# A change to a kernel

A Trainium2 kernel in raw Bass. Each change is traced through the code before it is run; then its result is given, and at the end why.

## The inputs

From the reference program:

~~~python
D_MODEL = 1024
BATCH = 1
SEQ = 256
DEPTH = 1
HGRN_EXPAND = 128
HGRN_WIDTH = D_MODEL
HGRN_HEADS = HGRN_WIDTH // HGRN_EXPAND
HGRN_HEAD_V = HGRN_WIDTH // HGRN_HEADS
HGRN_CHUNK = 16
POOL_WINDOWS = (2, 4, 8, 16)
POOL_GROUPS = len(POOL_WINDOWS)
POOL_WIDTH = D_MODEL
POOL_GROUP_DIM = POOL_WIDTH // POOL_GROUPS
D_FF = 4 * D_MODEL
IN_COLS = 4 * HGRN_WIDTH + POOL_WIDTH + 2 * D_MODEL
DEEPNORM_ALPHA = (2.0 * DEPTH) ** 0.25
DEEPNORM_BETA = (8.0 * DEPTH) ** -0.25
LN_EPS = 1e-5
RMS_EPS = 1e-6
N_MEM = 256
EPS = 1e-6
NEG = -1e30
ROPE_THETA = 10000.0
MOBA_HEADS = 8
MOBA_HD = 64
MOBA_WIDTH = MOBA_HEADS * MOBA_HD
MOBA_BLOCK = 256
MOBA_TOPK = 3
Q_CHUNK = 128
GMLP_GROUPS = 8
GMLP_GD = 64
GMLP_WIDTH = GMLP_GROUPS * GMLP_GD
GMLP_CHUNK = 128
N_BRANCH = 2
IN_COLS_2 = 3 * MOBA_WIDTH + 2 * GMLP_WIDTH + N_BRANCH * D_MODEL
XA_HEADS = 4
XA_HD = 128
XA_WIDTH = XA_HEADS * XA_HD
PEER_HEADS = 8
PEER_NKEYS = 128
PEER_N = PEER_NKEYS * PEER_NKEYS
PEER_DQ = 256
def setup_inputs(seed=0):
    out = dict(first_inputs(seed))
    for name, value in second_inputs(seed + 1).items():
        if name != "x":
            out[name + "_2"] = value
    return out
def setup_inputs(seed=0):
    import zlib
    import numpy as np
    out = dict(_drawn_inputs(seed))
    spreads = {}
    factors = {'lb_logits': 3.216,
     'hgrn_norm_g': 3.805,
     'norm_mix_g_2': 4.353,
     'gmlp_norm_g_2': 6.915,
     'norm_xa_g_2': 8.0,
     'norm_mem_g_2': 8.0,
     'norm_ffn_g_2': 27.84,
     'final_g_2': 31.91}
    for name, (base, spread) in spreads.items():
        noise = np.random.default_rng([zlib.crc32(name.encode()), seed]).standard_normal(out[name].shape)
        drawn = base * np.exp(spread * noise) if base else spread * noise
        out[name] = __import__('jax').numpy.asarray(drawn.astype(out[name].dtype))
    for name, factor in factors.items():
        out[name] = (out[name] * factor).astype(out[name].dtype)
    return out
~~~

## The kernel

This version passes the check below. Parts that the changes do not touch are left out, as marked.

~~~python
from contextlib import ExitStack
import numpy as np
import concourse.bass as bass
import concourse.mybir as mybir
P = 128
T = 256
MT = T // P
D = 1024
DC = D // P
HEADS = 8
CH = 16
NCH = T // CH
# ... lines 13 to 35 left out
BLOCK, RING, GROUPS = {}, {}, {}
# ... lines 37 to 46 left out
def half_end(b, h=1):
    return 2 * b + h + 1
def group_end(stage, j):
    nb, ng = GROUPS[stage]
    if ng < nb:
        return half_end(BLOCK[stage] + (nb // ng) * (j + 1) - 1)
    per = ng // nb
    return half_end(BLOCK[stage] + j // per, 1 if per == 1 else (j % per) * 2 // per)
SPLIT, _k = {}, 0
for _n, _p in [("x", 2), ("pooled", 4), ("o", 4), ("m", 4), ("mem", 4), ("ln1", 4), ("h", 16),
# ... lines 57 to 61 left out
for _n, _k in [("kT", 4), ("sc", 4), ("sx", 4), ("U", 2 * NPAIR - 2), ("osum", 1), ("obc", 4), ("memT", 4), ("ln1T", 4),
# ... lines 63 to 80 left out
        self.eng, self.sem, self.n, self.dyn = eng, sem, 0, 0
# ... lines 82 to 111 left out
def build(nc, weights, vecs, consts, xT, x, mem, rows, gws, gbs, subkeys, experts, out):
    ctx = ExitStack()
    with ctx:
# ... lines 115 to 124 left out
        def unit(name, u, shape, dt=F32, off=0):
            size = int(np.prod(shape[1:])) * 4
            o = BASE + SMALL + u * UB + off
            assert o + size <= BASE + SMALL + 24 * UB
            return nc.alloc_sbuf_tensor_at(name, shape, dt, offset=o)
        def sem(name):
            return ctx.enter_context(nc.semaphore(name))
        con = small("con", [P, NCON])
        vec = small("vec", [P, NVEC])
        def C(n):
            o, k = CON[n]
            return con[:, o:o + k]
        ident, ones = C("ident"), C("ones")
        raw = [unit(f"raw{s}", s, [P, DC, 256]) for s in range(4)]
        w_lo = [unit(f"w_lo{s}", s, [P, DC, 256], F32R) for s in range(4)]
        w_hi = [unit(f"w_hi{s}", 4 + s, [P, DC, 256], F32R) for s in range(4)]
# ... lines 141 to 147 stand in the diff
        KE = unit("KE", 16, [P, HEADS, T])
        G = unit("G", 17, [P, HEADS, T])
        EG = unit("EG", 18, [P, HEADS, T])
        KI = unit("KI", 19, [P, HEADS, T])
        VN = unit("VN", 10, [P, MT, HEADS, P])
        KE2 = unit("KE2", 18, [P, HEADS, T])
        KN = unit("KN", 17, [P, MT, HEADS, P])
        PT = unit("PT", 20, [P, MT, HEADS, P])
        S = unit("S", 21, [P, 2, HEADS, P])
        SD = unit("SD", 15, [P, HEADS, P])
        OG = unit("OG", 22, [P, HEADS, T])
        PV = unit("PV", 23, [P, DC, T])
        sumA = unit("sumA", 12, [P, DC, T + 16])
        sumB = unit("sumB", 12, [P, 6, T + 16], off=8 * (T + 16) * 4)
        GA = unit("GA", 19, [P, DC, T])
        GB = unit("GB", 16, [P, DC, T])
        SQ = unit("SQ", 20, [P, HEADS, MT, P])
        DG = unit("DG", 17, [P, HEADS * MT, P])
        MB = unit("MB", 14, [P, DC, T])
        AM = unit("AM", 18, [P, 4, 2, T])
        MEM = unit("MEM", 21, [P, MT, D])
        XR = unit("XR", 23, [P, MT, D])
        LNR = unit("LNR", 22, [P, 2, D])
        HT = pair("HT", 14, FF // P, 18)
# ... lines 172 to 177 stand in the diff
        GA2 = unit("GA2", 14, [P, DC, T])
        GB2 = unit("GB2", 15, [P, DC, T])
        QR = unit("QR", 16, [P, 2, 2, T])
        KR = unit("KR", 16, [P, 2, 2, T], off=4096)
        V2 = unit("V2", 17, [P, MT, 512])
        GU = unit("GU", 17, [P, 4, T], off=4096)
        GV = unit("GV", 18, [P, MT, 512])
        WS = unit("WS", 18, [P, 8, P], off=4096)
        R1 = unit("R1", 9, [P, 2, T])
        R2 = unit("R2", 9, [P, 2, T], off=2048)
        AS = unit("AS", 19, [P, 4, 384])
        ATT = unit("ATT", 20, [P, 4, 384])
        AT = pair("AT", 22, 4, 22, 4096)
        GM = pair("GM", 16, 4, 16, 4096)
        GR = unit("GR", 20, [P, 512], off=6144)
        BS = unit("BS", 19, [P, 4, P], off=6144)
        ZB = unit("ZB", 21, [P, 2, 2, MT, P])
        MA = unit("MA", 9, [P, DC, T])
# ... lines 196 to 199 left out
        AXo = pair("AXo", 12, 4, 12, 4096)
        H4 = unit("H4", 10, [P, DC, T])
        PQW = {j: unit(f"PQW{j}", u, [P, DC, 256])
               for j, u in ((2, 14), (3, 15), (4, 7), (5, 4), (6, 9), (7, 13))}
        QP = unit("QP", 20, [P, 2, T], off=6144)
# ... lines 205 to 207 left out
        XO_END = half_end(PQ0 - 1)
# ... lines 209 to 212 left out
        for n, u, j in ((10, 3, 0), (19, 0, 1), (35, 14, 2), (52, 15, 3), (69, 7, 4), (86, 4, 5), (99, 9, 6),
                        (103, 13, 7), (104, 10, 7)):
            OPENED[n] = (u, half_end(PQ0 + j))
# ... lines 216 to 225 left out
        R = {u: unit(f"R{u}", u, [P, 2 * D]) for u in sorted(_uses)}
        eq0 = unit("eq0", 17, [P, 2, 16, 16], off=4096)
# ... lines 228 to 250 left out
        eq = unit("eq", 20, [P, 2, 16, 16], off=4096)
# ... lines 252 to 260 left out
        psum = ctx.enter_context(nc.psum_tensor("ps", [P, 8, 512], F32))
        def bank(r):
            return psum[:, r % 2, :]
        def aux(a):
            return psum[:, 2 + a % 2, :]
        TURNED = ("ln1T", "h2T")
        def norm_turn(m, q):
            return ("h3Ta", q) if m == 0 else (("h3Tb", "h3Tc")[q], 0)
# ... lines 269 to 275 stand in the diff
        def wait_query(eng, j, m):
            if m:
                eng.wait_ge(gemm_done, half_end(PQ0 + j))
            else:
                eng.wait_ge(half_done, 5 + j)
            return bank(RING["pq"] + QUERIES.index((j, m)))[:, 0:T]
        raw_ready = [sem(f"raw_ready{s}") for s in range(4)]
        hi_ready, lo_ready = sem("hi_ready"), sem("lo_ready")
        split_hi, split_lo = sem("split_hi"), sem("split_lo")
        first_in, gemm_done = sem("first_in"), sem("gemm_done")
        drained = [sem(f"drained{s}") for s in range(2)]
# ... lines 287 to 297 left out
        intra_done, o_done, sq_done, o_var, o_std = (
            sem("intra_done"), sem("o_done"), sem("sq_done"), sem("o_var"), sem("o_std"))
        diag_ready, o_ready, pooled_ready, m_ready = (
            sem("diag_ready"), sem("o_ready"), sem("pooled_ready"), sem("m_ready"))
        mem_sq, mem_ms, mem_sd, mem_z = sem("mem_sq"), sem("mem_ms"), sem("mem_sd"), sem("mem_z")
        ln_var, ln_std, ln_z, ln_op = sem("ln_var"), sem("ln_std"), sem("ln_z"), sem("ln_op")
        x_res = sem("x_res")
# ... lines 305 to 310 stand in the diff
            sem("gv_sq"), sem("gv_ms"), sem("gv_sd"), sem("gv_n"), sem("ws_masked"), sem("gm_ready"))
        m2_ready = sem("m2_ready")
        half_done, xn_sq, xn_ms, xn_sd, xn_r, xn_gain, xt_second = (
            sem("half_done"), sem("xn_sq"), sem("xn_ms"), sem("xn_sd"), sem("xn_r"), sem("xn_gain"),
            sem("xt_second"))
        top_v, top_e, idx_ready = sem("top_v"), sem("top_e"), sem("idx_ready")
        row_in = {u: sem(f"row_in{u}") for u in R}
# ... lines 318 to 323 left out
        def group(eng, stage, j):
            eng.wait_ge(gemm_done, group_end(stage, j))
            return bank(RING[stage] + j)
        def drain(ins, stage, j):
            ins.then_inc(drained[(RING[stage] + j) % 2], 1)
        def wait_drained(eng, stage, j):
            r = RING[stage] + j
            eng.wait_ge(drained[r % 2], r // 2 + 2)
        def wide(eng, stage, n):
            eng.wait_ge(gemm_done, half_end(BLOCK[stage] + WBLOCKS[stage] * (n // 2 + 1) - 1))
            return psum[:, 4 + n, :]
# ... lines 335 to 341 left out
        def has_lo(eng, name, j):
            eng.wait_ge(split_lo, SPLIT[name] + j + 1)
# ... lines 344 to 360 left out
        def v3(ap, n):
            return ap.rearrange("p (a b) -> p a b", a=n)
        block = ctx.enter_context(nc.Block())
        @block.sync
        def _(sp):
            def load_x(h):
                sp.dma_start(XF[:, 4 * h:4 * h + 4, :], xT[:, 4 * h:4 * h + 4, :]).then_inc(x_in[h], 16)
            def load(b, s, after=None):
                if after is not None:
                    sp.wait_ge(gemm_done, after)
# ... lines 371 to 375 left out
            half = DC // 2 * 256
# ... lines 377 to 386 left out
            with sp.Fori(0, BLOCK["xq"] // 4) as i:
                for s in range(4):
                    load(i * 4 + (4 + s), s, i * 8 + half_end(s))
# ... lines 390 to 392 left out
            load(BLOCK["xq"] + 1, (BLOCK["xq"] + 1) % 4, half_end(BLOCK["wo2"] + 1))
# ... lines 394 to 396 left out
            for j in range(2):
                load(BLOCK["xo"] + j, (BLOCK["xo"] + j) % 4, half_end(BLOCK["wo2"] + 2 + j))
# ... lines 399 to 411 left out
        def _(pe):
            def take(s, ready):
                pe.wait_ge(lo_ready, ready)
                return w_hi[s], w_lo[s]
            def free_bank(r):
                pe.wait_ge(drained[r % 2], r // 2 + 1)
            def parts(w, op):
                return ((w[0], op[1]), (w[1], op[0]), (w[0], op[0]))
            def across(dst, w, op, ks, first=True, last=True, k0=0):
                for c in range(2):
                    for i in ks:
                        for n, (a, b) in enumerate(parts(w, op)):
                            mm = pe.matmul(dst[:, c * T:(c + 1) * T], a[:, i, c * P:(c + 1) * P],
# ... lines 425 to 427 left out
                                           skip_group_check=True)
                return mm
            def down(dst, w, op, ks, first=True, last=True, k0=0):
                for m in range(MT):
                    for i in ks:
                        for n, (a, b) in enumerate(parts(w, op)):
                            mm = pe.matmul(dst[:, m * 256:(m + 1) * 256],
# ... lines 435 to 437 left out
                                           skip_group_check=True)
                return mm
            def halves_of(kind, dst, s, op, ready, need=None, first=True, last=True, k0=0, mid=None):
                for h in range(2):
                    if mid and h == 1:
                        mid()
                    w = take(s, ready + h)
                    if need:
                        has_lo(pe, *need[h])
                    kind(dst, w, op, range(4 * h, 4 * h + 4), first and h == 0, last and h == 1, k0
                         ).then_inc(gemm_done, 1)
            def one(stage, j, op, kind, need=None, mid=None):
                r, b = RING[stage] + j, BLOCK[stage] + j
                free_bank(r)
                halves_of(kind, bank(r), b % 4, op, half_end(b, 0), need, mid=mid)
            def query(j, m, hs=(0, 1)):
# ... lines 454 to 456 left out
                for h in hs:
# ... lines 458 to 467 left out
                    if m:
                        mm.then_inc(gemm_done, 1)
# ... lines 470 to 481 left out
            def wide_groups(stage, op, name=None, mid=None):
                for g in range(2):
                    if mid and g == 1:
                        mid()
                    for k in range(WBLOCKS[stage]):
                        b = BLOCK[stage] + WBLOCKS[stage] * g + k
                        for h in range(2):
# ... lines 489 to 491 left out
                            for m in range(MT):
                                for i in (2 * h, 2 * h + 1):
                                    for n, (a, o) in enumerate(parts(w, op)):
                                        mm = pe.matmul(
# ... lines 496 to 499 left out
                                            skip_group_check=True)
                            mm.then_inc(gemm_done, 1)
            def first_of(name):
                return ((name, 1), (name, 3))
            def halves(stage, j, op, kind, need=None):
                b = BLOCK[stage] + j
                for h in range(2):
# ... lines 507 to 511 left out
                    kind(bank(r), w, op, range(4 * h, 4 * h + 4), k0=-4 * h).then_inc(gemm_done, 1)
# ... lines 513 to 555 left out
            def intra(q):
# ... lines 557 to 559 left out
                for h in range(4 * q, 4 * q + 4):
                    dst = psum[:, 4 + h // 2, (h % 2) * T:(h % 2 + 1) * T]
                    for m in range(MT):
                        mm = pe.matmul(dst[:, m * P:(m + 1) * P], VN[:, m, h, :], PT[:, m, h, :],
                                       start=(h % 2 == 0 and m == 0), stop=True,
                                       skip_group_check=True)
                mm.then_inc(intra_done, 1)
            def before(c):
# ... lines 568 to 571 left out
                for h in range(HEADS):
                    t0 = (h % 2) * T + c * PAIR
                    mm = pe.matmul(psum[:, 4 + h // 2, t0:t0 + PAIR], S[:, c % 2, h, :],
                                   Q[:, h, c * PAIR:(c + 1) * PAIR], start=False, stop=True,
                                   skip_group_check=True)
# ... lines 577 to 586 left out
            one("pv", 0, opA, across)
            ke_turn(0)
            ke_turn(1)
            one("pv", 1, opA, across)
            ke_turn(2)
            ke_turn(3)
            one("pv", 2, opA, across)
            scores(0)
            scores(1)
            one("pv", 3, opA, across)
            scores(2)
            scores(3)
            one("og", 0, opA, across)
            cross(0)
            cross(1)
            one("og", 1, opA, across)
            cross(2)
            cross(3)
            one("og", 2, opA, across)
# ... lines 606 to 608 left out
            for n in range(1, NPAIR):
                st, j = [("og", 3), ("ga", 0), ("ga", 1), ("ga", 2), ("ga", 3), ("gb", 0),
                         ("gb", 1)][n - 1]
                one(st, j, opA, across, mid=lambda: before(n))
                if n < NPAIR - 1:
                    adds(n)
            one("gb", 2, opA, across)
# ... lines 616 to 623 left out
            one("gb", 3, opA, across, mid=lambda: head_sums(1).then_inc(aux_done, 1))
            def pool_groups(h):
                b = BLOCK["pool"]
                w = take(b % 4, half_end(b, h))
                for g in (2 * h, 2 * h + 1):
                    has_lo(pe, "pooled", g)
                    r = RING["pool"] + g
                    free_bank(r)
                    mm = across(bank(r), w, opB, range(2 * g, 2 * g + 2))
                mm.then_inc(gemm_done, 1)
# ... lines 634 to 644 left out
            one("wa", 0, opC, across, first_of("o"))
            for j in range(1, 4):
                one("wa", j, opC, across)
# ... lines 648 to 650 left out
            def memory_rest():
                to_across("memT", MEM, 2)
                to_across("memT", MEM, 3)
            wide_groups("wo", opA, "m", memory_rest)
            has_lo(pe, "mem", 3)
            one("xka", 0, opB, across)
            pe.wait_ge(ln_z, 1)
# ... lines 658 to 671 stand in the diff
            def turn_mixed():
                pe.wait_ge(rms_z, 2)
                for j in range(4):
                    to_across("h2T", XN, j)
            one("xkb", 0, opB, across, mid=turn_mixed)
            one("q2", 0, opC, across, first_of("h2"))
            one("q2", 1, opC, across)
            for j in range(2):
                one("k2", j, opC, across)
            for j in range(2):
                one("v2", j, opC, down)
            def att_scores(a):
# ... lines 684 to 687 left out
                for part in range(2):
                    for h in range(4):
                        rw = slice(32 * h, 32 * h + 32)
                        dst = psum[:, 4 + h, :]
                        mm = pe.matmul(dst[:, 0:P], QR[rw, a, part, 0:P], KR[rw, a, part, 0:P],
                                       start=(part == 0), stop=(part == 1), skip_group_check=True)
                        mm = pe.matmul(dst[:, P:3 * P], QR[rw, a, part, P:T], KR[rw, a, part, :],
                                       start=False, stop=(part == 1), skip_group_check=True)
                mm.then_inc(quad_done, 1)
            def att_turn(a):
                pe.wait_ge(att_p, a + 1)
                for h in range(4):
                    for n in range(3):
                        mm = pe.transpose(psum[:, 4 + h, n * P:(n + 1) * P],
                                          AS[:, h, n * P:(n + 1) * P], ident)
                mm.then_inc(quad_done, 1)
            def att_values(a):
# ... lines 705 to 708 left out
                for h in range(4):
# ... lines 710 to 712 left out
                    pe.matmul(o, V2[:, 0, vs], ATT[:, h, 0:T], start=True, stop=False,
                              skip_group_check=True)
                    mm = pe.matmul(o[:, P:T], V2[:, 1, vs], ATT[:, h, T:3 * P], start=False,
                                   stop=True, skip_group_check=True)
                mm.then_inc(aux_done, 1)
            def spatial(n):
                dst = free_aux("z", n)
                for c in range(2):
                    for m in range(MT):
                        for half in range(2):
                            g = 2 * (2 * n + c) + half
                            mm = pe.matmul(dst[64 * half:64 * half + 64,
                                               (c * MT + m) * P:(c * MT + m + 1) * P],
                                           GV[:, m, g * 64:(g + 1) * 64], WS[:, g, :],
                                           start=True, stop=True, skip_group_check=True)
                mm.then_inc(aux_done, 1)
            att_scores(0)
            for j in range(2):
                one("gu", j, opC, across)
            att_turn(0)
            one("gv", 0, opC, down)
            att_scores(1)
            one("gv", 1, opC, down)
            att_values(0)
            one("ga2", 0, opC, across)
            one("ga2", 1, opC, across)
            att_turn(1)
            one("ga2", 2, opC, across)
            att_values(1)
            one("ga2", 3, opC, across)
            one("gb2", 0, opC, across)
            one("gb2", 1, opC, across)
# ... lines 745 to 748 left out
            one("gb2", 2, opC, across)
            one("gb2", 3, opC, across)
            for j in range(2):
                halves("ma", j, AT, across, "at")
            for j in range(2):
                halves("gm", j, GM, across, "gm")
            def side_half(stage, op, g, m, k, h):
                nk = WBLOCKS[stage]
                b = BLOCK[stage] + nk * g + k
                w = take(b % 4, half_end(b, h))
                for i in (2 * h, 2 * h + 1):
                    for n, (a, o) in enumerate(parts(w, op)):
                        mm = pe.matmul(psum[:, 4 + 2 * m + g, :], o[:, 4 * k + i, m * P:(m + 1) * P],
# ... lines 762 to 764 left out
                                       skip_group_check=True)
                if m:
                    mm.then_inc(gemm_done, 1)
# ... lines 768 to 773 left out
            def both_sides(stage, op, name):
                nk = WBLOCKS[stage]
                for k in range(nk):
                    b = BLOCK[stage] + k
                    for h in range(2):
                        w = take(b % 4, half_end(b, h))
                        has_lo(pe, name, 2 * k + h)
                        for m in range(MT):
                            for i in (2 * h, 2 * h + 1):
                                for n, (a, o) in enumerate(parts(w, op)):
                                    mm = pe.matmul(psum[:, 4 + 2 * m, :], o[:, 4 * k + i, m * P:(m + 1) * P],
# ... lines 785 to 787 left out
                                                   skip_group_check=True)
                        mm.then_inc(gemm_done, 1)
# ... lines 790 to 796 left out
            def cross_query(m, pieces):
                r = RING["xq"] + m
                for k, h in pieces:
# ... lines 800 to 810 left out
                    if m:
                        mm.then_inc(gemm_done, 1)
# ... lines 813 to 889 left out
            def sums(it, g):
                m = it // 8
                pe.wait_ge(dg_ready, 8 * it + g + 1)
                for k in range(*PICKS[it][g]):
                    rows_ = wait_row(pe, it, k)
                    for n in range(2):
                        mm = pe.matmul(psum[:, 4 + 2 * m + n, :], DIAG[:, k, :],
                                       rows_[:, D + n * 512:D + (n + 1) * 512],
                                       start=(it % 8 == 0 and k == 0), stop=True,
                                       skip_group_check=True)
# ... lines 900 to 932 left out
        def _(act):
            st = Steps(act, act_step)
            def upper(s, in_at, first=False, halves_=(0, 1)):
                for h in halves_:
                    if h or not first:
                        act.wait_ge(raw_ready[s], in_at)
                    else:
                        act.wait_ge(first_in, 16)
                    act.activation(w_hi[s][:, 4 * h:4 * h + 4, :], raw[s][:, 4 * h:4 * h + 4, :],
                                   ACT.Copy).then_inc(hi_ready, 1)
# ... lines 943 to 950 left out
            def evac(stage, j, dst, func, further=True):
                pb = group(act, stage, j)
                drain(act.activation(dst, v3(pb, 2), func), stage, j)
                if further:
                    ahead(BLOCK[stage] + j + 3)
            def hi_of(j, src, op):
                act.activation(two(op, j)[0], src, ACT.Copy).then_inc(split_hi, 1)
            def hi_turned(name, j, op, gain=None):
                pa = batch(act, name, j)
                if gain is None:
                    return act.activation(two(op, j)[0], v3(pa, 2), ACT.Copy).then_inc(split_hi, 1)
                for c in (2 * j, 2 * j + 1):
                    g = vec[:, VEC[gain] + c:VEC[gain] + c + 1]
                    src = pa[:, (c % 2) * T:(c % 2 + 1) * T]
                    ins = act.activation(op[0][:, c, :], src, ACT.Copy, scale=g)
# ... lines 966 to 986 left out
            for j in range(4):
                evac("pv", j, PV[:, 2 * j:2 * j + 2, :], ACT.Copy)
                for n in (2 * j, 2 * j + 1) if j < 2 else ():
                    pa = batch(act, "kT", n)
                    drain_aux(act.activation(KN[:, n // 2, 4 * (n % 2):4 * (n % 2) + 4, :], v3(pa, 4),
                                             ACT.Copy), "kT", n)
            def after_chunks():
                act.wait_ge(o_done, 1)
                act.activation(SQ[:, :, :, :].rearrange("p h m t -> p (h m t)"),
                               psum[:, 4:8, :].rearrange("p a b -> p (a b)"), ACT.Square
                               ).then_inc(sq_done, 1)
                act.dma_start(MEM[:, :, :], mem.rearrange("(m p) d -> p m d", p=P)).then_inc(mem_in, 16)
                for g in range(4):
                    act.wait_ge(pooled_ready, g + 1)
                    hi_of(g, PV[:, 2 * g:2 * g + 2, :], opB)
            for st_, dst in (("og", OG), ("ga", GA), ("gb", GB)):
# ... lines 1003 to 1005 left out
                for j in range(4):
# ... lines 1007 to 1009 left out
                    if (st_, j) == ("gb", 2):
                        act.wait_ge(o_var, 1)
                        act.activation(st16[:, :], st16[:, :], ACT.Sqrt).then_inc(o_std, 1)
                        has_lo(act, "pooled", 3)
# ... lines 1014 to 1020 left out
            for j in range(4):
                act.wait_ge(o_ready, j + 1)
                hi_of(j, OG[:, 2 * j:2 * j + 2, :], opC)
            ahead(31)
            st.sync()
            act.activation(mrs[:, :], msq[:, :], ACT.Copy).then_inc(mem_sq, 1)
# ... lines 1027 to 1029 left out
            for j in range(4):
                ahead(31 + j)
                act.wait_ge(m_ready, j + 1)
                hi_of(j, AM[:, j], opA)
            for j in range(4):
                hi_turned("memT", j, opB, "memg")
# ... lines 1036 to 1040 left out
            evac("xka", 0, KX[:, 0:2, :], ACT.Copy, further=False)
            for j in range(4):
                act.wait_ge(ln_op, j + 1)
                hi_of(j, LT[:, j % 2], opC)
                if j == 1:
                    ahead(BLOCK["up"] + 2)
            r0, b0 = RING["up"], BLOCK["up"]
# ... lines 1048 to 1061 stand in the diff
            act.dma_start(LNR[:, :, :], rows[2:4, :].partition_broadcast(P)).then_inc(rows_in, 16)
            ahead(BLOCK["xkb"])
            act.wait_ge(ln_var, 2)
            act.activation(rst[:, :], rst[:, :], ACT.Sqrt).then_inc(ln_std, 1)
            def warm(func):
                st.then(act.activation(lbd[:, 2:3], C("zero"), func))
            def root(n):
                act.wait_ge(rms_ms, n)
                act.activation(rst[:, :], rst[:, :], ACT.Sqrt).then_inc(rms_sd, 1)
            def scaled(n):
                act.wait_ge(rms_rst, n)
                act.activation(XN[:, 1, :], XR[:, 1, :], ACT.Copy, scale=rst[:, 1:2]).then_inc(rms_z, 1)
            act.wait_ge(gemm_done, half_end(BLOCK["down"] + 15))
# ... lines 1075 to 1088 left out
            for j in range(2):
                evac("xv", j, VX[:, :, 256 * j:256 * j + 256], ACT.Copy, further=False)
            for j in range(4):
                hi_turned("h2T", j, opC, "mixg")
                if j == 1:
                    ahead(BLOCK["q2"] + 1)
            evac("xkb", 0, KX[:, 2:4, :], ACT.Copy, further=False)
            ahead(BLOCK["q2"] + 2)
            ahead(BLOCK["v2"] + 1)
            for j in range(2):
                evac("v2", j, V2[:, :, 256 * j:256 * j + 256], ACT.Copy)
# ... lines 1100 to 1110 left out
            def turned(a, n, src, dst):
                act.wait_ge(quad_done, n)
                act.activation(dst, src, ACT.Copy).then_inc(att_t, 1)
# ... lines 1114 to 1117 left out
            turned(0, 2, psum[:, 4:8, 0:384], ATT[:, :, :])
# ... lines 1119 to 1133 left out
            turned(1, 4, psum[:, 4:8, 0:384], ATT[:, :, :])
            for j in range(2, 4):
                evac("ga2", j, GA2[:, 2 * j:2 * j + 2, :], ACT.Sigmoid)
            hi_of(1, v3(batch(act, "pv1"), 2), AT)
# ... lines 1138 to 1144 left out
            for j in range(4):
                act.wait_ge(m2_ready, j + 1)
                hi_of(j, AM[:, j], opC)
                if j:
                    ahead(BLOCK["wo2"] + j - 1)
                else:
                    act.wait_ge(gemm_done, half_end(BLOCK["ma"] + 1))
                    act.dma_start(LNR[:, :, :], rows[5:7, :].partition_broadcast(P)).then_inc(rows2_in, 16)
            ahead(BLOCK["wo2"] + 3)
            act.wait_ge(gemm_done, half_end(BLOCK["gm"] + 1))
# ... lines 1155 to 1168 left out
            def hi_side(m, q):
                act.activation(opB[0][:, 4 * q:4 * q + 4, m * P:(m + 1) * P],
                               v3(batch(act, *norm_turn(m, q)), 4), ACT.Copy).then_inc(split_hi, 1)
            def cross_rows(m):
                if m:
                    act.wait_ge(gemm_done, half_end(xq + 1))
# ... lines 1175 to 1177 left out
                drain(act.activation(QN[:, m, :], bank(RING["xq"] + m), ACT.Copy, scale=rst[:, m:m + 1]),
                      "xq", m)
            def cross_across(m):
                name = ("qTa", "qTb")[m]
                drain_aux(act.activation(QX[:, :, m * P:(m + 1) * P], v3(batch(act, name), 4), ACT.Copy), name)
# ... lines 1183 to 1192 left out
            def cross_turned(m, n):
                act.wait_ge(quad_done, 7 + 4 * m + n)
                act.activation(XT[:, 2 * n:2 * n + 2, :, m * P:(m + 1) * P],
                               psum[:, 4 + 2 * m + n, :].rearrange("p (h s t) -> p h s t", h=2, s=2),
                               ACT.Copy).then_inc(xt_second if n else att_t, 1)
            def values_hi(m):
                act.activation(AXo[0][:, :, m * P:(m + 1) * P], v3(batch(act, ("xpva", "xpvb")[m]), 4),
                               ACT.Copy).then_inc(split_hi, 1)
            def rows_across(name, m):
                drain_aux(act.activation(H4[:, 0:4, m * P:(m + 1) * P], v3(batch(act, name, 0), 4),
# ... lines 1203 to 1241 left out
            def head_scores(j, m):
                name = scores_of(j, m)
                act.wait_ge(xn_r, 3 + m)
                drain_aux(act.activation(SC[:, m, 2 * j:2 * j + 2, :], v3(batch(act, *name)[:, 0:T], 2),
# ... lines 1246 to 1263 left out
            def queries(j, m):
                drain(act.activation(QP[:, :, m * P:(m + 1) * P], v3(wait_query(act, j, m), 2), ACT.Copy),
# ... lines 1266 to 1333 left out
            act.activation(YO[:, 1, 512:D], XN[:, 1, 512:D], ACT.Copy, scale=rst[:, 1:2]).then_inc(fin_z, 1)
        @block.vector
        def _(dve):
            st = Steps(dve, dve_step)
            for s in range(2):
                dve.engine_nop().then_inc(drained[s], 1)
# ... lines 1340 to 1362 left out
            def low_half(w, ready, h):
                ks = slice(4 * h, 4 * h + 4)
                dve.wait_ge(hi_ready, ready)
                dve.tensor_tensor(w_lo[w][:, ks, :], raw[w][:, ks, :], w_hi[w][:, ks, :],
                                  ALU.subtract).then_inc(lo_ready, 1)
# ... lines 1368 to 1373 left out
            for h in range(2):
                ks = slice(4 * h, 4 * h + 4)
                dve.wait_ge(x_in[h], 16)
                dve.tensor_copy(opA[0][:, ks, :], XF[:, ks, :]).then_inc(split_hi, 1)
# ... lines 1378 to 1557 left out
                st.do(dve.scalar_tensor_tensor(out=MB[:, 2 * j, :], in0=pb[:, 0:T], scalar=V("ps", 2 * j),
                                               in1=GB[:, 2 * j, :], op0=ALU.mult, op1=ALU.mult))
                drain(dve.scalar_tensor_tensor(out=MB[:, 2 * j + 1, :], in0=pb[:, T:], scalar=V("ps", 2 * j + 1),
                                               in1=GB[:, 2 * j + 1, :], op0=ALU.mult, op1=ALU.mult),
                      "pool", j)
# ... lines 1563 to 1580 left out
            for j in range(2, 4):
                lo_of(j, OG[:, 2 * j:2 * j + 2, :], opC, "o")
# ... lines 1583 to 1585 left out
            dve.tensor_scalar(mrs[:, :], mrs[:, :], 1.0 / D, RMS_EPS, ALU.mult, ALU.add
# ... lines 1587 to 1593 left out
            for j in range(4):
                pb = group(dve, "wa", j)
                drain(dve.tensor_tensor(AM[:, j], v3(pb, 2), GA[:, 2 * j:2 * j + 2, :], ALU.mult),
                      "wa", j)
                wait_drained(dve, "wa", j)
                dve.tensor_tensor(AM[:, j], AM[:, j], MB[:, 2 * j:2 * j + 2, :], ALU.add
                                  ).then_inc(m_ready, 1)
                lo_of(j, AM[:, j], opA, "m")
                if j < 3:
                    ahead_low(32 + j)
            lo_turned("mem", "memT", 0, opB, "memg")
            ahead_low(35)
            lo_turned("mem", "memT", 1, opB, "memg")
            ahead_low(36)
            def norm(stage, n):
                for j in range(4):
                    if stage == "wo" and j == 2:
                        lo_turned("mem", "memT", 2, opB, "memg")
                        lo_turned("mem", "memT", 3, opB, "memg")
# ... lines 1613 to 1617 left out
                    dve.scalar_tensor_tensor(out=xs, in0=xs, scalar=ALPHA, in1=wide(dve, stage, j),
                                             op0=ALU.mult, op1=ALU.add).then_inc(wide_drained, 1)
# ... lines 1620 to 1625 left out
                dve.tensor_scalar(rst[:, :], mv[:, :, 1], LN_EPS, None, ALU.add).then_inc(ln_var, 1)
# ... lines 1627 to 1634 left out
                if stage == "down":
                    for m in range(MT):
                        dve.scalar_tensor_tensor(
                            out=XR[:, m, :], in0=XR[:, m, :], scalar=rst[:, m:m + 1], in1=LNR[:, 1, :],
                            op0=ALU.mult, op1=ALU.add).then_inc(x_new, 1)
# ... lines 1640 to 1647 left out
            def gain_and_bias(done):
                for m in range(MT):
                    st.then(dve.tensor_tensor(XR[:, m, :], XR[:, m, :], LNR[:, 0, :], ALU.mult))
                    dve.tensor_tensor(XR[:, m, :], XR[:, m, :], LNR[:, 1, :], ALU.add
# ... lines 1652 to 1654 left out
            for j in range(4):
                pa = batch(dve, "ln1T", j)
                if j >= 2:
                    has_lo(dve, "ln1", j - 2)
                for c in (2 * j, 2 * j + 1):
                    ins = dve.tensor_scalar(LT[:, j % 2, c % 2, :], pa[:, (c % 2) * T:(c % 2 + 1) * T],
                                            V("ln1g", c), V("ln1b", c), ALU.mult, ALU.add)
                    if c % 2 == 0:
                        st.do(ins)
                drain_aux(ins, "ln1T", j)
                wait_aux(dve, "ln1T", j)
                dve.engine_nop().then_inc(ln_op, 1)
                if j % 2:
                    lo_of(j - 1, LT[:, 0], opC, "ln1")
                    lo_of(j, LT[:, 1], opC, "ln1")
            ahead_low(BLOCK["up"] + 2)
# ... lines 1671 to 1684 stand in the diff
            ahead_low(BLOCK["down"] + 5)
            dve.wait_ge(x_res, 2)
            norm("down", 2)
            def rms(n):
                dve.wait_ge(rms_sq, n)
                if n > 1:
                    st.then(dve.tensor_reduce(rst[:, :], ssq[:, :, 0:2], AX, ALU.add))
                dve.tensor_scalar(rst[:, :], ssq[:, :, 0] if n == 1 else rst[:, :], 1.0 / D, RMS_EPS,
                                  ALU.mult, ALU.add).then_inc(rms_ms, 1)
# ... lines 1694 to 1704 left out
            rms_across(1, "h2T", "mixg", opC)
# ... lines 1706 to 1708 left out
            for stage, dst in (("q2", QR), ("k2", KR)):
                for j in range(2):
                    ahead_low(BLOCK[stage] + j + 2)
                    pb = group(dve, stage, j)
                    st.do(dve.tensor_tensor(R1[:, :, :], v3(pb, 2), cos, ALU.mult))
                    st.then(dve.tensor_tensor(R2[:, :, :], v3(pb, 2), sin, ALU.mult))
                    st.do(dve.tensor_tensor(dst[:, j, 0, :], R1[:, 0, :], R2[:, 1, :], ALU.subtract))
                    drain(dve.tensor_tensor(dst[:, j, 1, :], R1[:, 1, :], R2[:, 0, :], ALU.add), stage, j)
                    wait_drained(dve, stage, j)
            def att_softmax(a):
                dve.wait_ge(quad_done, 2 * a + 1)
                st.then(dve.scalar_tensor_tensor(
                    out=AS[:, :, :], in0=psum[:, 4:8, 0:384], scalar=float(MHD) ** -0.5,
                    in1=C("amask").rearrange("p (a b) -> p a b", a=1).broadcast_to([P, 4, 384]),
                    op0=ALU.mult, op1=ALU.add))
# ... lines 1724 to 1749 left out
            def att_out(a):
                pa = batch(dve, f"pv{a}")
                drain_aux(lower(a, v3(pa, 2), AT, "at"), f"pv{a}")
# ... lines 1753 to 1755 left out
            dve.tensor_scalar(ssq[:, :, 2], ssq[:, :, 1], 1.0 / 512, RMS_EPS, ALU.mult, ALU.add
# ... lines 1757 to 1766 left out
            for n in range(2):
# ... lines 1768 to 1770 left out
                for m in range(MT):
                    ins = dve.tensor_tensor(
                        ZB[:, n, :, m, :], pa.rearrange("p (c m t) -> p c m t", c=2, m=MT)[:, :, m, :],
                        bs, ALU.add)
# ... lines 1775 to 1783 left out
            for j in range(4):
# ... lines 1785 to 1787 left out
                drain(dve.tensor_tensor(MA[:, 2 * j:2 * j + 2, :], v3(pb, 2),
                                        GA2[:, 2 * j:2 * j + 2, :], ALU.mult), "ma", j)
            wait_stage(dve, "ma", 4)
            for j in range(4):
                pb = group(dve, "gm", j)
                drain(dve.tensor_tensor(AM[:, j], v3(pb, 2), GB2[:, 2 * j:2 * j + 2, :], ALU.mult),
# ... lines 1794 to 1803 left out
            def residual_side(stage, n, m, g):
                if stage == "wo2" and g == 0:
                    dve.wait_ge(gemm_done, half_end(BLOCK["wo2"] + 1))
                elif m:
                    dve.wait_ge(gemm_done, half_end(BLOCK["wo2"] + 3 if stage == "wo2" else BLOCK["xo"] + g))
# ... lines 1809 to 1811 left out
                dve.tensor_tensor(xs, xs, psum[:, 4 + 2 * m + g, :], ALU.add).then_inc(wide_drained, 1)
# ... lines 1813 to 1823 left out
            def lo_side(m, q):
# ... lines 1825 to 1828 left out
                drain_aux(dve.tensor_tensor(opB[1][sl], v3(pa, 4), opB[0][sl], ALU.subtract), *norm_turn(m, q))
# ... lines 1830 to 1848 left out
            def values_lo(m):
# ... lines 1850 to 1853 left out
                drain_aux(dve.tensor_tensor(AXo[1][:, :, ts], v3(pa, 4), AXo[0][:, :, ts], ALU.subtract), name)
                lo_drained("ax", name, 0)
            def rows_across(name, m):
                drain_aux(dve.tensor_copy(H4[:, 4:8, m * P:(m + 1) * P], v3(batch(dve, name, 1), 4)), name, 1)
# ... lines 1858 to 1951 left out
            def index(it, ks):
                dve.scalar_tensor_tensor(out=IDX[:, it, ks], in0=ef[:, 0, ks], scalar=float(NK), in1=ef[:, 1, ks],
                                         op0=ALU.mult, op1=ALU.add).then_inc(idx_ready, 1)
# ... lines 1955 to 2068 left out
            for g in range(8):
                dot_rows(14, g)
                if g == 1:
                    dve.wait_ge(fin_sq, 1)
                    dve.tensor_scalar(rst[:, 0:1], ssq[:, 0, 0:1], RMS_EPS, None, ALU.add).then_inc(fin_ms, 1)
# ... lines 2074 to 2088 left out
            halves_ = (slice(0, 512), slice(512, D))
# ... lines 2090 to 2093 left out
            for cs in halves_:
                dve.scalar_tensor_tensor(out=XR[:, 1, cs], in0=R[UNIT_OF[255]][:, D + cs.start:D + cs.stop],
                                         scalar=coef[:, 1, 15:16], in1=XR[:, 1, cs],
                                         op0=ALU.mult, op1=ALU.add).then_inc(fin_x, 1)
# ... lines 2098 to 2110 left out
        def _(pool):
# ... lines 2112 to 2114 left out
            def free_slot(n):
# ... lines 2116 to 2119 left out
                elif OPENED[n][1] is not None:
                    pool.wait_ge(gemm_done, OPENED[n][1])
# ... lines 2122 to 2206 left out
~~~

## The check

Each version is built for the chip and then run in the instruction-level simulator with its race detector on. The run must end, and the outputs must be finite and agree with the reference within bounds. A version can fail by a data race, a semaphore race, a deadlock, NaN or inf, wrong values, a read of memory that it has not written, or a refusal by the build. The simulator fills memory that was never written with NaN and refuses most reads of bytes that still belong to an earlier tile.

## Change 1, to the kernel above

~~~diff
--- before.py
+++ after.py
@@ -141,7 +141,9 @@
         def pair(name, u, chunks, u2=None, off2=0):
             return (unit(name + "_hi", u, [P, chunks, T], F32R),
                     unit(name + "_lo", u + 1 if u2 is None else u2, [P, chunks, T], F32R, off=off2))
-        opA, opB, opC = pair("opA", 8, DC), pair("opB", 10, DC), pair("opC", 12, DC)
+        opA, opB = pair("opA", 8, DC), pair("opB", 10, DC)
+        both_C = unit("both_C", 12, [P, 2, DC, T], F32R)
+        opC = both_C[:, 0, :, :], both_C[:, 1, :, :]
         XF = unit("XF", 14, [P, DC, T])
         Q = unit("Q", 14, [P, HEADS, T])
         FK = unit("FK", 15, [P, HEADS, T])
@@ -172,6 +174,7 @@
         RL = unit("RL", 9, [P, 2, 2, T])
         RQ = unit("RQ", 9, [P, 2, 2, T], off=4096)
         LT = unit("LT", 21, [P, 2, 2, T])
+        US = unit("US", 21, [P, 2, 2, T], off=4096)
         KX = unit("KX", 8, [P, XH, T])
         VX = unit("VX", 8, [P, MT, XH * XHD], off=4096)
         XN = unit("XN", 21, [P, MT, D])
@@ -269,7 +272,11 @@
         def aux_bank(name, j):
             if name == "h4Ta":
                 return psum[:, 4 + j, :]
+            if name == "ln1T" and j >= 2:
+                return psum[:, 4 + j, :]
             return psum[:, 2 + j, :] if name in TURNED and j >= 2 else aux(AUX[name] + j)
+        def up_banks(s):
+            return psum[:, 4 + 2 * (s % 2):6 + 2 * (s % 2), :]
         def scores_of(j, m):
             i = QUERIES.index((j, m))
             return ("psa", 0) if i == 0 else ("psb", i - 1) if i < 3 else ("psc", i - 3)
@@ -305,6 +312,7 @@
         rms_sq, rms_ms, rms_sd, rms_z, rms_rst = (
             sem("rms_sq"), sem("rms_ms"), sem("rms_sd"), sem("rms_z"), sem("rms_rst"))
         x_new = sem("x_new")
+        up_copied, up_summed = sem("up_copied"), sem("up_summed")
         quad_done, quad_read = sem("quad_done"), sem("quad_read")
         att_max, att_exp, att_p, att_t = sem("att_max"), sem("att_exp"), sem("att_p"), sem("att_t")
         gv_sq, gv_ms, gv_sd, gv_n, ws_masked, gm_ready = (
@@ -658,14 +666,27 @@
             for j in range(4):
                 to_across("ln1T", XR, j)
             b0, r0 = BLOCK["up"], RING["up"]
-            one("up", 0, opC, across, first_of("ln1"))
-            for j in range(1, 4):
-                one("up", j, opC, across)
+            def up_block(s, ready, need=None):
+                dst = up_banks(s)
+                for h in range(2):
+                    w_up, w_down = take((b0 + s) % 4, ready + h)
+                    if need:
+                        has_lo(pe, *need[h])
+                    for c in range(2):
+                        for k in range(4 * h, 4 * h + 4):
+                            pe.matmul(dst[:, c, :], w_up[:, k, c * P:(c + 1) * P], both_C[:, :, k, :],
+                                      start=(k == 0), stop=False, skip_group_check=True)
+                            mm = pe.matmul(dst[:, c, 0:T], w_down[:, k, c * P:(c + 1) * P], both_C[:, 0, k, :],
+                                           start=False, stop=(k == 7), skip_group_check=True)
+                    mm.then_inc(gemm_done, 1)
+            for s in range(4):
+                free_bank(r0 + s)
+                up_block(s, half_end(b0 + s, 0), first_of("ln1") if s == 0 else None)
             with pe.Fori(1, 4) as i:
                 for s in range(4):
-                    b, r = b0 + s, r0 + s
-                    pe.wait_ge(drained[r % 2], i * 2 + (r // 2 + 1))
-                    halves_of(across, bank(r), b % 4, opC, i * 8 + half_end(b, 0))
+                    pe.wait_ge(drained[(r0 + s) % 2], i * 2 + ((r0 + s) // 2 + 1))
+                    up_block(s, i * 8 + half_end(b0 + s, 0))
+            wait_drained(pe, "up", 14)
             wide_groups("down", HT, "h")
             for j in range(2):
                 one("xv", j, opB, down)
@@ -1048,14 +1069,17 @@
             with act.Fori(0, 4) as i:
                 for s in range(4):
                     act.wait_ge(gemm_done, i * 8 + half_end(b0 + s))
+                    act.activation(US[:, s % 2], up_banks(s)[:, :, 0:T], ACT.Copy).then_inc(up_copied, 1)
+                    b = b0 + s + 3
+                    upper(b % 4, i * 16 + 16 * (b // 4 + 1), halves_=(0,))
+                    act.wait_ge(up_summed, i * 4 + (s + 1))
                     act.wait_ge(split_lo, i * 4 + (SPLIT["h"] + s - 1))
-                    act.activation(RL[:, s % 2], v3(bank(r0 + s), 2), ACT.Relu
+                    act.activation(RL[:, s % 2], US[:, s % 2], ACT.Relu
                                    ).then_inc(drained[(r0 + s) % 2], 1)
                     act.wait_ge(drained[(r0 + s) % 2], i * 2 + ((r0 + s) // 2 + 2))
                     act.activation(HT[0][:, bass.ds(i * 8 + 2 * s, 2), :], RL[:, s % 2], ACT.Square
                                    ).then_inc(split_hi, 1)
-                    b = b0 + s + 3
-                    upper(b % 4, i * 16 + 16 * (b // 4 + 1))
+                    upper(b % 4, i * 16 + 16 * (b // 4 + 1), halves_=(1,))
             split_to[0] += 16
             ahead(BLOCK["down"] + 4)
             act.wait_ge(x_res, 2)
@@ -1671,14 +1695,17 @@
             with st.loop(0, 4, 4) as i:
                 for s in range(4):
                     b = BLOCK["up"] + s + 3
-                    for h in range(2):
-                        low_half(b % 4, i * 8 + half_end(b, h), h)
+                    dve.wait_ge(up_copied, i * 4 + (s + 1))
+                    dve.tensor_tensor(US[:, s % 2], US[:, s % 2], up_banks(s)[:, :, T:], ALU.add
+                                      ).then_inc(up_summed, 1)
+                    low_half(b % 4, i * 8 + half_end(b, 0), 0)
                     dve.wait_ge(split_hi, i * 4 + (SPLIT["h"] + s + 1))
                     dve.wait_ge(split_lo, i * 4 + (SPLIT["h"] + s))
                     st.then(dve.tensor_tensor(RQ[:, s % 2], RL[:, s % 2], RL[:, s % 2], ALU.mult))
                     cs = bass.ds(i * 8 + 2 * s, 2)
                     dve.tensor_tensor(HT[1][:, cs, :], RQ[:, s % 2], HT[0][:, cs, :], ALU.subtract
                                       ).then_inc(split_lo, 1)
+                    low_half(b % 4, i * 8 + half_end(b, 1), 1)
             low_to[0] += 16
             dve.wait_ge(rows_in, 16)
             gain_and_bias(x_res)
~~~

### Trace

1. The diff hunk by hunk.
 - opC becomes two views of `both_C` at unit 12, shape [P,2,8,256], F32R.
 - `US` is added at unit 21, offset 4096, shape [P,2,2,256].
 - `aux_bank` moves "ln1T" batches 2 and 3 from banks 4, 5 to 6, 7. `up_banks(s)` gives banks 4-5 or 6-7.
 - Semaphores `up_copied` and `up_summed` are added.
 - PE: `up_block` issues one 512-wide and one 256-wide matmul per chunk; `wait_drained(pe, "up", 14)` precedes "down".
 - ACT: copies the left half to US, waits for the sum, and splits `upper` by halves.
 - DVE: adds the right half and splits `low_half`.

2. Space of `both_C`. One opC half is 8*256*4 = 8192 bytes, and the old pair stood in units 12 and 13. A unit is taken as 8192, the size of the `raw` and `w_lo` slots, which step by one unit. The new tensor is 16384 bytes, so `both_C[:, 0]` and `both_C[:, 1]` cover the same bytes as before. Printed users index `op[0][:, c, :]` or `o[:, 4 * k + i, ...]`, which a three-dimensional view allows. `two` is left out.

3. Is the arithmetic the same? The old parts are hi·lo, lo·hi and hi·hi. Now `w_up[:, k, ...]` against `both_C[:, :, k, :]` gives w_hi·x_hi in columns 0:256 and w_hi·x_lo in 256:512. `w_down` against `both_C[:, 0, k, :]` adds w_lo·x_hi to 0:256. ACT copies 0:T and DVE adds T:, so all three products are in the sum.

4. PSUM accumulation. `start=(k == 0)` is on the first matmul of each c, which writes its whole bank of 512 fp32. Each c has its own bank, so neither start clears the other's bits. Later matmuls have start False and add. Columns 256:512 never see stop=True. The Trainium skill's PSUM page states that last_mm behaves as 0x0, so the values do not depend on it, and `skip_group_check=True` is passed.

5. Operand rules for the new matmul. The moving operand is [128, 2, 256] with a step of 2048 elements between hi and lo, inside one tensor row of 4096 elements, with partitions from dim 0. 512 columns is the moving limit and fills one bank. The output is [128, 512] against a moving view of [128, 2, 256]: element counts agree, ranks differ. No printed line shows whether the builder compares ranks, so a small doubt remains. The DVE add has one PSUM input and one SBUF input, and ACT copies [P,2,256] to [P,2,256]; both are legal.

6. Who held banks 4-7 before? "wo" used all four, through `psum[:, 4 + n, :]`. PE waits `pe.wait_ge(ln_z, 1)` before turning ln1. `norm` reads all four banks before it emits `ln_var`, and the normalised rows come after that; the `ln_z` lines are left out but lie behind the variance. So ln1T in banks 6 and 7, and block 0 in 4 and 5, follow the wo reads.

7. Can up block 1 overwrite banks 6, 7 while DVE still reads ln1T batch 2 or 3? Block 0, h=1 runs `has_lo(pe, "ln1", 3)`. DVE produces lo 3 after its `tensor_scalar` for j=3, `drain_aux` and `wait_aux`. Block 1 follows in PE order, so those reads are over. Block 0, h=0 waits only for lo 1, but writes banks 4, 5, which ln1T no longer uses. That closes the bank move.

8. Bank reuse in the loop. Block n+2 takes block n's banks. PE waits `drained[(r0+s)%2]` at `i*2 + ((r0+s)//2+1)`, the value after the drain two blocks back. That increment sits on the Relu, issued after `act.wait_ge(up_summed, i * 4 + (s + 1))`. First trips: block 2 waits for Relu 0, behind ACT copy 0 and DVE add 0. Middle: i=2, s=1 is block 9, waiting for block 7, both on banks 6-7. Last: block 15 waits for block 13. ACT and DVE share a bank only in turn, since DVE waits `up_copied`.

9. Semaphore counts. `up_copied` is raised only by ACT and `up_summed` only by DVE, once a block: 1 at i=0,s=0; 10 at i=2,s=1; 16 at i=3,s=3. Both sides use `i * 4 + (s + 1)`. `gemm_done` still rises twice per block, from the last matmul of a half, and PE matmuls complete in program order.

10. Could the new order deadlock? At step s ACT waits block s, copies, runs upper half 0 of block s+3, waits the sum, then Relu, Square and upper half 1. DVE waits the copy, adds, runs low half 0 (needs upper half 0, already issued), waits `split_hi`, writes the low part, then low half 1 (needs upper half 1, which needs only the Square). The raw load of block s+3 waits for block s-1, which is complete. PE at s+2 needs Relu s. No wait points backwards. `hi_ready` rises half 0 then half 1, matching 2b+1 and 2b+2.

11. Weight slots: upper for block s+3 overwrites the slot of block s-1. ACT has already waited `gemm_done` for block s, so PE's reads of s-1 are over. DVE's `w_lo` write follows through `hi_ready`.

12. US bytes. US holds 2*2*256*4 = 4096 bytes, so it fills 4096..8191 of unit 21 behind LT. MEM lies there too, but PE finished turning it inside "wo". A sharper question is `HT = pair("HT", 14, FF // P, 18)`: 32 chunks of 1024 bytes make the low part units 18..21. Unit 21 holds chunks 24..31, so US[0] lies on chunks 28, 29 and US[1] on 30, 31.

13. When does `HT[1]` write those chunks? The slice is `i * 8 + 2 * s`: i=3, s=2 gives 28, 29; s=3 gives 30, 31. At s=2 DVE writes after `split_hi` of that block, raised by a Square issued after ACT waited for its own Relu, the last read of US[0]. Step s=3 uses US[1] only; chunks 30, 31 are written after its Relu. No later copy into US follows, so the overlay holds.

14. US reuse across blocks: copy n+2 into US[s%2] follows Relu n on ACT, whose completion was waited through `drained`, and DVE's add n was waited through `up_summed`. RL and RQ keep their `split_lo` waits.

15. Entering "down". Group 0 writes banks 4, 5; `wait_drained(pe, "up", 14)` asks r//2+2, the count after block 14's Relu, and block 14 is the last user of 4-5. Group 1 writes 6, 7, last read for block 15. Take of block down+2, half 1 needs the `low_half` placed after block 15's HT write, so it orders that read too. XN, in unit 21, is written only after "down".

16. Weighing: no ordering fault was found. The riskiest new access is US on top of HT's low chunks 28..31, closed by `dve.wait_ge(split_hi, i * 4 + (SPLIT["h"] + s + 1))`. What remains is the mixed-rank matmul and left-out helpers. The forecast is that the version passes.

Verdict before the run: it passes the check (chance of passing: 83 in 100).

### Result

The version passed the check. It also gave the right result on a Trainium2 chip.

## Why change 1 passed

A near version failed with a data race:

~~~text
PsumBankConflict: PSUM bank conflict (core 0): PE WRITE(ps) and the earlier DVE READ(ps) both use PSUM bank 4, partitions 0-31, and nothing orders them: the earlier instruction is DVE instruction #369 and engine PE is only synchronized with DVE instructions through #365.
Prior Instruction I-8407 : DVE TensorTensor wait:S[up_copied]>=R[DVE_tmp_8404] out=[dt.float32@US_99_set:[[1024, 128], [1, 512]]] in=[dt.float32@US_99_set:[[1024, 128], [1, 512]], dt.float32@ps_set+2304:[[4096, 128], [512, 2], [1, 256]]] op=AluOpType.add  update:S[up_summed]++1
[cut]
~~~

From that version to this one:

~~~diff
--- before.py
+++ after.py
@@ -687,4 +687,5 @@
                     pe.wait_ge(drained[(r0 + s) % 2], i * 2 + ((r0 + s) // 2 + 1))
                     up_block(s, i * 8 + half_end(b0 + s, 0))
+            wait_drained(pe, "up", 14)
             wide_groups("down", HT, "h")
             for j in range(2):
~~~

The easiest place to break is the handover from "up" to "down". `up_block` now accumulates in banks 4-7, and `wide_groups("down", HT, "h")` opens its first group in banks 4 and 5, which block 14 (i=3, s=2) used last. Block 14's readers are the ACT copy and then the DVE add into `US`. `wait_drained(pe, "up", 14)` waits for `r // 2 + 2`, a count that block 14's Relu raises. That Relu stands behind `act.wait_ge(up_summed, i * 4 + (s + 1))`, so the add has finished.

The near version lacks only that line. The message names DVE instruction #369, a read at `ps_set+2304`: 4*512 + 256, the right half of bank 4, updating `up_summed`. That is an even block's add, likely block 14's. PE knew DVE only through #365, likely the `low_half` of block 13's trip that prepares the first "down" weights (13 + 3 = 16). Weight readiness therefore does not cover block 14's add.

The rule comes from the message and from the Trainium skill's PSUM page: two engines on one bank and quadrant must be ordered. The page reports a hardware error for such an overlap; the near version on a chip is not run.

The trace in hindsight. Step 15 decided it: it ties `wait_drained` to the Relu of block 14, the block that used banks 4 and 5 last, and the near version's message shows what its absence allows. The final weighing put the `US` overlay on HT first; step 12's chunks 28 to 31 and step 13's order recount correctly, but no near run tests them. Recounted too: `up_copied` 10 at block 9 and 16 at block 15, and 16384 bytes for `both_C`. Step 6 rested on left-out `ln_z` lines, step 2 on an assumed unit size, and step 15's bank order on left-out "down" lines. The pass settles step 5's doubt about operand ranks, and the correct chip run supports it.

To carry over. When a loop's accumulation moves into PSUM banks that a later stage also writes, check that the later stage's first matmul into each bank waits for the last reader of that bank on every engine; a wait for its weights may reach only an earlier block.
